# A change to a kernel

A Trainium2 kernel in raw Bass for eight cores. Each change is traced through the code before it is run; then its result is given, and at the end why.

## The reference

~~~python
import math
import jax, jax.numpy as jnp
from jax import lax
import numpy as np
D_MODEL = 1024
BATCH = 32
SEQ = 2048
DEPTH = 4
GRID_W = 64
ROPE_THETA = 10000.0
Q_BLOCK = 128
EPS = 1e-6
MLA_HEADS = 16
MLA_NOPE = 64
MLA_ROPE = 32
MLA_QK = MLA_NOPE + MLA_ROPE
MLA_V = 64
Q_LORA = 384
KV_LORA = 256
GQA_HEADS = 16
GQA_KV_HEADS = 4
GQA_GROUP = GQA_HEADS // GQA_KV_HEADS
GQA_HD = D_MODEL // GQA_HEADS
D_FF = ((8 * D_MODEL + 3 * 256 - 1) // (3 * 256)) * 256
N_MIXERS = 2
N_MLA_LAYERS = (DEPTH + 1) // 2
N_GQA_LAYERS = DEPTH // 2
kernel_name = "interleaved_mla_gqa_axial_swiglu_encoder"
def rmsnorm(x, g):
    xf = x.astype(jnp.float32)
    y = xf * lax.rsqrt(jnp.mean(xf * xf, axis=-1, keepdims=True) + EPS)
    return (y * g.astype(jnp.float32)).astype(x.dtype)
def grid_positions(seq_len):
    rows = seq_len // GRID_W
    row = jnp.repeat(jnp.arange(rows, dtype=jnp.int32), GRID_W)
    col = jnp.tile(jnp.arange(GRID_W, dtype=jnp.int32), rows)
    return row, col
def rope_table(pos, dim):
    inv = ROPE_THETA ** (-jnp.arange(0, dim, 2, dtype=jnp.float32) / dim)
    ang = pos.astype(jnp.float32)[:, None] * inv[None, :]
    return jnp.cos(ang), jnp.sin(ang)
def axial_tables(row, col, rot_dim):
    half = rot_dim // 2
    cr, sr = rope_table(row, half)
    cc, sc = rope_table(col, half)
    return (cr, sr, cc, sc)
def rope_1d(x, cos, sin):
    d2 = x.shape[-1] // 2
    x1, x2 = x[..., :d2], x[..., d2:]
    c = cos[:, None, :]
    s = sin[:, None, :]
    return jnp.concatenate([x1 * c - x2 * s, x2 * c + x1 * s], axis=-1)
def axial_rope(x, tabs):
    cr, sr, cc, sc = tabs
    half = x.shape[-1] // 2
    xf = x.astype(jnp.float32)
    out = jnp.concatenate([rope_1d(xf[..., :half], cr, sr),
                           rope_1d(xf[..., half:], cc, sc)], axis=-1)
    return out.astype(x.dtype)
def blocked_attention(q, k, v, scale):
    B, S, HKV, G, Dk = q.shape
    nb = S // Q_BLOCK
    qb = q.reshape(B, nb, Q_BLOCK, HKV, G, Dk).transpose(1, 0, 2, 3, 4, 5)
    def one_block(q_blk):
        s = jnp.einsum('bqkgd,bskd->bkgqs', q_blk, k,
                       preferred_element_type=jnp.float32) * scale
        p = jax.nn.softmax(s, axis=-1).astype(v.dtype)
        return jnp.einsum('bkgqs,bskd->bqkgd', p, v)
    out = lax.map(one_block, qb)
    Dv = v.shape[-1]
    return out.transpose(1, 0, 2, 3, 4, 5).reshape(B, S, HKV * G, Dv)
def mla_mixer(h, w_in, q_lora_norm, w_uq, kv_lora_norm, w_ukv, q_norm, k_norm, w_o, tabs):
    B, S, _ = h.shape
    lat = h @ w_in
    c_q = rmsnorm(lat[..., :Q_LORA], q_lora_norm)
    c_kv = rmsnorm(lat[..., Q_LORA:Q_LORA + KV_LORA], kv_lora_norm)
    k_r = lat[..., Q_LORA + KV_LORA:][:, :, None, :]
    q = (c_q @ w_uq).reshape(B, S, MLA_HEADS, MLA_QK)
    kv = (c_kv @ w_ukv).reshape(B, S, MLA_HEADS, MLA_NOPE + MLA_V)
    k_nope, v = kv[..., :MLA_NOPE], kv[..., MLA_NOPE:]
    q_nope = rmsnorm(q[..., :MLA_NOPE], q_norm[:MLA_NOPE])
    q_rope = axial_rope(rmsnorm(q[..., MLA_NOPE:], q_norm[MLA_NOPE:]), tabs)
    k_nope = rmsnorm(k_nope, k_norm[:MLA_NOPE])
    k_rope = axial_rope(rmsnorm(k_r, k_norm[MLA_NOPE:]), tabs)
    k_rope = jnp.broadcast_to(k_rope, (B, S, MLA_HEADS, MLA_ROPE))
    q_full = jnp.concatenate([q_nope, q_rope], axis=-1)[:, :, :, None, :]
    k_full = jnp.concatenate([k_nope, k_rope], axis=-1)
    o = blocked_attention(q_full, k_full, v, MLA_QK ** -0.5)
    return o.reshape(B, S, MLA_HEADS * MLA_V) @ w_o
def gqa_mixer(h, w_qkv, q_norm, k_norm, w_o, tabs):
    B, S, _ = h.shape
    qkv = h @ w_qkv
    nq = GQA_HEADS * GQA_HD
    nk = GQA_KV_HEADS * GQA_HD
    q = qkv[..., :nq].reshape(B, S, GQA_HEADS, GQA_HD)
    k = qkv[..., nq:nq + nk].reshape(B, S, GQA_KV_HEADS, GQA_HD)
    v = qkv[..., nq + nk:].reshape(B, S, GQA_KV_HEADS, GQA_HD)
    q = axial_rope(rmsnorm(q, q_norm), tabs)
    k = axial_rope(rmsnorm(k, k_norm), tabs)
    q = q.reshape(B, S, GQA_KV_HEADS, GQA_GROUP, GQA_HD)
    o = blocked_attention(q, k, v, GQA_HD ** -0.5)
    return o.reshape(B, S, GQA_HEADS * GQA_HD) @ w_o
def swiglu(h, w_gate_up, w_down):
    gu = h @ w_gate_up
    g, u = gu[..., :D_FF], gu[..., D_FF:]
    return (jax.nn.silu(g) * u) @ w_down
def setup_inputs(seed: int = 0) -> dict:
    key = jax.random.key(seed)
    ks = jax.random.split(key, 20)
    def w(k, shape, fan_in):
        return jax.random.normal(k, shape, jnp.float32) * (fan_in ** -0.5)
    def gain(k, shape):
        return 1.0 + 0.02 * jax.random.normal(k, shape, jnp.float32)
    LA, LB, L = N_MLA_LAYERS, N_GQA_LAYERS, DEPTH
    return {
        "x": jax.random.normal(ks[0], (BATCH, SEQ, D_MODEL), jnp.float32),
        "mla_norm": gain(ks[1], (LA, D_MODEL)),
        "mla_w_in": w(ks[2], (LA, D_MODEL, Q_LORA + KV_LORA + MLA_ROPE), D_MODEL),
        "mla_q_lora_norm": gain(ks[3], (LA, Q_LORA)),
        "mla_w_uq": w(ks[4], (LA, Q_LORA, MLA_HEADS * MLA_QK), Q_LORA),
        "mla_kv_lora_norm": gain(ks[5], (LA, KV_LORA)),
        "mla_w_ukv": w(ks[6], (LA, KV_LORA, MLA_HEADS * (MLA_NOPE + MLA_V)), KV_LORA),
        "mla_q_norm": gain(ks[7], (LA, MLA_QK)),
        "mla_k_norm": gain(ks[8], (LA, MLA_QK)),
        "mla_w_o": w(ks[9], (LA, MLA_HEADS * MLA_V, D_MODEL), MLA_HEADS * MLA_V),
        "gqa_norm": gain(ks[10], (LB, D_MODEL)),
        "gqa_w_qkv": w(ks[11], (LB, D_MODEL, (GQA_HEADS + 2 * GQA_KV_HEADS) * GQA_HD), D_MODEL),
        "gqa_q_norm": gain(ks[12], (LB, GQA_HD)),
        "gqa_k_norm": gain(ks[13], (LB, GQA_HD)),
        "gqa_w_o": w(ks[14], (LB, GQA_HEADS * GQA_HD, D_MODEL), GQA_HEADS * GQA_HD),
        "ffn_norm": gain(ks[15], (L, D_MODEL)),
        "ffn_w_gate_up": w(ks[16], (L, D_MODEL, 2 * D_FF), D_MODEL),
        "ffn_w_down": w(ks[17], (L, D_FF, D_MODEL), D_FF),
    }
def reference(x, mla_norm, mla_w_in, mla_q_lora_norm, mla_w_uq, mla_kv_lora_norm,
              mla_w_ukv, mla_q_norm, mla_k_norm, mla_w_o, gqa_norm, gqa_w_qkv,
              gqa_q_norm, gqa_k_norm, gqa_w_o, ffn_norm, ffn_w_gate_up, ffn_w_down):
    S = x.shape[1]
    row, col = grid_positions(S)
    mla_tabs = axial_tables(row, col, MLA_ROPE)
    gqa_tabs = axial_tables(row, col, GQA_HD)
    for i in range(DEPTH):
        j = i // N_MIXERS
        if i % N_MIXERS == 0:
            h = rmsnorm(x, mla_norm[j])
            x = x + mla_mixer(h, mla_w_in[j], mla_q_lora_norm[j], mla_w_uq[j],
                              mla_kv_lora_norm[j], mla_w_ukv[j], mla_q_norm[j],
                              mla_k_norm[j], mla_w_o[j], mla_tabs)
        else:
            h = rmsnorm(x, gqa_norm[j])
            x = x + gqa_mixer(h, gqa_w_qkv[j], gqa_q_norm[j], gqa_k_norm[j],
                              gqa_w_o[j], gqa_tabs)
        h = rmsnorm(x, ffn_norm[i])
        x = x + swiglu(h, ffn_w_gate_up[i], ffn_w_down[i])
    return x
~~~

## The kernel

This version passes the check below. Parts that the changes do not touch are left out, as marked.

~~~python
import numpy as np
import ml_dtypes
from contextlib import ExitStack
from itertools import chain
import concourse.bass as bass
import concourse.mybir as mybir
from concourse.bass_utils import run_bass_kernel_spmd
F32 = mybir.dt.float32
BF16 = mybir.dt.bfloat16
ALU = mybir.AluOpType
AF = mybir.ActivationFunctionType
D = 1024
S = 2048
NCORE = 8
DFF = 2816
NJ = DFF // 128
EPS = 1e-6
DEPTH = 4
EH = [0, 1, 2, 3, 8, 9, 10, 11]
OH = [4, 5, 6, 7, 12, 13, 14, 15]
M_IN = 0
M_KR = M_IN + 5 * 1024
M_ROPE = M_KR + 768
M_WO = M_ROPE + 4 * 2176
M_END = M_WO + 8 * 1024
G_K = 0
G_V = G_K + 2 * 1024
G_Q = G_V + 2 * 1024
G_WO = G_Q + 8 * 1024
G_END = G_WO + 8 * 1024
ATT_END = max(M_END, G_END)
FFN_GU = ATT_END
FFN_DN = FFN_GU + NJ * 2048
XL = FFN_DN + 8 * NJ * 128
def pair_off(p):
    return M_ROPE + (p // 2) * 2176 + 384 + (p % 2) * 896
def _pcols():
    off = 0
    cols = {}
# ... lines 40 to 51 left out
PCOL, NPAR = _pcols()
# ... lines 53 to 94 left out
def _host_layout(inp):
    wb = np.zeros((DEPTH, 128, XL), np.float32)
    par = np.zeros((128, NPAR), np.float32)
    def kc_slab(w, cols):
        k = w.shape[0] // 128
        return w[:, cols].reshape(k, 128, len(cols)).transpose(1, 0, 2).reshape(128, -1)
    def put(i, off, a):
        wb[i, :, off:off + a.shape[1]] = a
    ar = np.arange
    for i in range(DEPTH):
        j = i // 2
        if i % 2 == 0:
# ... lines 107 to 128 left out
            par[:, PCOL[("mla_qn", j)]] = np.tile(inp["mla_q_norm"][j][:64], 2)
            par[:, PCOL[("mla_qr", j)]] = np.tile(inp["mla_q_norm"][j][64:96], 4)
            par[:, PCOL[("mla_kn", j)]] = np.tile(inp["mla_k_norm"][j][:64], 2)
            par[64:96, PCOL[("mla_kr", j)]] = inp["mla_k_norm"][j][64:96]
        else:
# ... lines 134 to 144 left out
            par[:, PCOL[("gqa_q", j)]] = np.tile(inp["gqa_q_norm"][j], 2)
            par[:, PCOL[("gqa_k", j)]] = np.tile(inp["gqa_k_norm"][j], 2)
# ... lines 147 to 157 left out
    def __init__(self, name, excl=False):
        self.name = name
        self.w = None
        self.r = {}
        self.excl = excl
ENGS = ("pe", "act", "dve", "pool", "sp")
LIMIT = 16000
class Plan:
    def __init__(self):
        self.ops = {e: [] for e in ENGS}
        self.cnt = {e: 0 for e in ENGS}
        self.gen = {e: 0 for e in ENGS}
        self.waited = {e: {} for e in ENGS}
        self.dcnt = {}
        self.inckeys = []
        self._incset = set()
    def _addkey(self, k):
        if k not in self._incset:
            self._incset.add(k)
            self.inckeys.append(k)
# ... lines 178 to 218 left out
    def _mark(self, tk, reads, writes):
# ... lines 220 to 229 left out
        for b in writes:
            b.w = tk
            b.r = {}
    def op(self, eng, fn, reads=(), writes=(), signal=True):
        if any(b.excl for b in reads):
            writes = list(writes) + [b for b in reads if b.excl]
            reads = [b for b in reads if not b.excl]
        waits = self._need(eng, self._collect(reads, writes))
        if signal:
# ... lines 239 to 244 left out
            self._addkey(key)
            self.ops[eng].append((waits, fn, key, 1))
        else:
            g, c = self.gen[eng], self.cnt[eng]
# ... lines 249 to 251 left out
            tk = (("e", eng, g), c + 1)
            self.ops[eng].append((waits, fn, None, 0))
        self._mark(tk, reads, writes)
        return tk
    def dma(self, q, fn, semid, reads=(), writes=()):
        waits = self._need(q, self._collect(reads, writes))
        key = ("d", semid)
        self.dcnt[key] = self.dcnt.get(key, 0) + 16
        tk = (key, self.dcnt[key])
        self._addkey(key)
        self.ops[q].append((waits, fn, key, 16))
        self._mark(tk, reads, writes)
        return tk
    def last_tickets(self):
        tks = []
        for e in ("pe", "act", "dve", "pool"):
            if self.gen[e] > 0 or self.cnt[e] > 0:
                tks.append((("e", e, self.gen[e]), self.cnt[e]))
        return tks
    def barrier(self, extra=()):
        tks = self.last_tickets() + list(extra)
        for e in ENGS:
            waits = self._need(e, tks)
            if waits:
                self.ops[e].append((waits, None, None, 0))
    def wait_only(self, eng, tks):
        waits = self._need(eng, tks)
        if waits:
            self.ops[eng].append((waits, None, None, 0))
LAYERS = (0, 1, 2, 3)
MAIN_COST = {0: 2999.0, 1: 2768.0}
FILL_COST = 2112.0
class Banks:
    def __init__(self, items):
        self.free = list(items)
    def get(self):
        return self.free.pop(0)
    def put(self, b):
        self.free.append(b)
class WStream:
    def __init__(self, slots, bufs, fetch, pieces):
        self.slots = slots
        self.bufs = bufs
        self.fetch = fetch
        self.pieces = pieces
        self.n = len(slots)
        self.head = 0
        self.started = False
    def start(self):
        self.started = True
        for i in range(min(self.n, len(self.pieces))):
            self.fetch(i % self.n, self.pieces[i])
    def take(self):
        if not self.started:
            self.start()
        i = self.head
        self.head += 1
        return i
    def slot(self, i):
        return self.slots[i % self.n], self.bufs[i % self.n]
    def done(self, i):
        if i + self.n < len(self.pieces):
            self.fetch(i % self.n, self.pieces[i + self.n])
END = object()
def merge(gens):
    st = [[g, 0.0, w, None] for (g, w) in gens if g is not None]
    while st:
        st.sort(key=lambda s: s[1] / s[2])
        for s in st:
            if s[3] is not None:
                if not s[3]():
                    continue
                s[3] = None
            v = next(s[0], END)
            if v is END:
                st.remove(s)
            elif callable(v):
                s[3] = v
            else:
                s[1] += v or 0.0
            break
        else:
            raise RuntimeError("both streams wait")
def adv(g, n):
    for _ in range(n):
        v = next(g, END)
        if callable(v):
            yield v
            next(g, END)
def build_nc(n_seq=4, layers=LAYERS):
    nc = bass.Bass("TRN2", target_bir_lowering=False)
    xin = nc.dram_tensor("xT", [n_seq, D, S], F32, kind="ExternalInput").ap()
    wfp = nc.dram_tensor("wblob", [DEPTH, 128, XL], F32, kind="ExternalInput").ap()
    par_d = nc.dram_tensor("params", [128, NPAR], F32, kind="ExternalInput").ap()
    cm_d = nc.dram_tensor("cmat", [128, 640], BF16, kind="ExternalInput").ap()
    tab_d = nc.dram_tensor("tabs", [2, 4, 128, 1024], BF16, kind="ExternalInput").ap()
    wbf = nc.dram_tensor("wbf", [DEPTH, 128, XL], BF16, kind="Internal").ap()
    xres = nc.dram_tensor("xres", [n_seq, D, S], F32, kind="Internal").ap()
    yout = nc.dram_tensor("yT", [n_seq, D, S], F32, kind="ExternalOutput").ap()
    P = Plan()
    with ExitStack() as es:
        def sb(name, shape, dt):
            return es.enter_context(nc.sbuf_tensor(name, shape, dt))
        def ps(name, shape):
            return es.enter_context(nc.psum_tensor(name, shape, F32))
        NT = 72
        R = sb("R_sb", [128, NT * 512], BF16)
        V = sb("V_sb", [128, 2 * 16 * 192], BF16)
        XN = sb("XN_sb", [128, 8 * 512], F32)
        XRF = sb("XRF_sb", [128, 3 * 512], F32)
        HF = sb("HF_sb", [128, 8 * 512], BF16)
        ACTT = sb("ACT_sb", [128, NJ * 512], BF16)
        FW = sb("FW_sb", [128, 6 * 1408], BF16)
        AW = sb("AW_sb", [128, 4 * 1024], BF16)
        TAB = sb("TAB_sb", [128, 2 * 1024], BF16)
        PTT = sb("PT_sb", [128, 3 * 1024], BF16)
        CM = sb("CM_sb", [128, 640], BF16)
        PAR = sb("PAR_sb", [128, NPAR], F32)
        GS = sb("GS_sb", [128, 3 * 512], F32)
        SG = sb("SG_sb", [128, 3 * 512], F32)
        RSF = sb("RSF_sb", [128, 512], F32)
        RST = sb("RST_sb", [128, 2 * 512], F32)
        RQ = sb("RQ_sb", [128, 4 * 512], BF16)
        SQA = sb("SQA_sb", [128, 512], F32)
        SQN = sb("SQN_sb", [128, 512], BF16)
        SQT = sb("SQ_sb", [128, 2 * 512], BF16)
        QGT = sb("QG_sb", [128, 2 * 512], BF16)
        TA = sb("TA_sb", [128, 512], F32)
        TB = sb("TB_sb", [128, 512], F32)
        RDEN = sb("RDEN_sb", [128, 512], F32)
        psS = [ps("psS0", [128, 1024]), ps("psS1", [128, 1024])]
        psX = [ps(f"psX{i}", [128, 512]) for i in range(4)]
        def cols(t, i, n=512):
            return t[:, i * n:(i + 1) * n]
        tb_ = [Buf(f"t{i}") for i in range(NT)]
        vb = [[Buf(f"v{i}_{t}") for t in range(4)] for i in range(2)]
        xnb = [Buf(f"xn{i}") for i in range(8)]
        xrfb = [Buf(f"xrf{i}") for i in range(3)]
        hfb = [Buf(f"hf{i}") for i in range(8)]
# ... lines 391 to 394 left out
        ptb = [Buf(f"pt{i}") for i in range(3)]
        gsb = [Buf(f"gs{i}") for i in range(3)]
        sgb = [Buf(f"sg{i}") for i in range(3)]
        rsfb, tab_, tbb, rdb = Buf("rsf"), Buf("ta"), Buf("tb"), Buf("rden")
# ... lines 399 to 404 left out
        bS = [[Buf(f"S{i}{h}", True) for h in range(2)] for i in range(2)]
        xd = {(s_, kc, tt): Buf(f"xd{s_}_{kc}_{tt}") for s_ in range(n_seq) for kc in range(8) for tt in range(4)}
        wreg = {}
        SB = Banks([(psS[i][:, h * 512:(h + 1) * 512], bS[i][h]) for i in range(2) for h in range(2)])
        XB = Banks([(psX[i][:, :], Buf(f"X{i}", True)) for i in range(4)])
        def tile(i, r0=0, r1=128):
            return R[r0:r1, i * 512:(i + 1) * 512]
        def vview(p):
            return V[:, p * 3072:(p + 1) * 3072].rearrange("p (a c b) -> p a c b", c=3, b=64)
        ones_ap = CM[:, C_ONES:C_ONES + 128]
        def pcol(name, idx, k=0, R_=128, r0=0):
            c = PCOL[(name, idx)] + k
            return PAR[r0:R_, c:c + 1]
        def mm(out, lhsT, rhs, start, stop, reads, writes, signal):
            P.op("pe", lambda e: e.matmul(out, lhsT=lhsT, rhs=rhs, start=start, stop=stop), reads, writes, signal)
        def act(out, in_, func, reads, writes, scale=1.0, bias=0.0):
            P.op("act", lambda e: e.activation(out=out, in_=in_, func=func, bias=bias, scale=scale), reads, writes)
        def tt_(eng, out, in0, in1, op, reads, writes):
            P.op(eng, lambda e: e.tensor_tensor(out=out, in0=in0, in1=in1, op=op), reads, writes)
        def ts_(eng, out, in0, scalar, op, reads, writes):
            P.op(eng, lambda e: e.tensor_scalar(out=out, in0=in0, scalar1=scalar, scalar2=None, op0=op), reads, writes)
        def stt_(eng, out, in0, scalar, in1, reads, writes):
            P.op(eng, lambda e: e.scalar_tensor_tensor(out=out, in0=in0, scalar=scalar, in1=in1, op0=ALU.mult, op1=ALU.mult), reads, writes)
        def copy_(eng, out, in_, reads, writes):
            P.op(eng, lambda e: e.tensor_copy(out=out, in_=in_), reads, writes)
        def dma(q, out, in_, semid, reads, writes):
            P.dma(q, lambda e: e.dma_start(out=out, in_=in_), semid, reads, writes)
        def memset_(eng, out, v, writes):
            P.op(eng, lambda e: e.memset(out, v), [], writes)
        dma("sp", CM[:], cm_d, "cm", [], [cmb])
        dma("sp", PAR[:], par_d, "par", [], [parb])
        CH = 4096
        casts = []
        for li in layers:
# ... lines 439 to 442 left out
            for (rname, c0, c1) in regs + [("gu", FFN_GU, FFN_DN), ("dn", FFN_DN, XL)]:
# ... lines 444 to 448 left out
                rb.w = (("d", f"cast{li}{rname}"), 16 * len(spans))
        def cast_next(n=1):
            for _ in range(n):
                if casts:
                    li, rname, (c0, c1) = casts.pop(0)
                    if P.cnt["pe"]:
                        P.wait_only("pool", [(("e", "pe", P.gen["pe"]), P.cnt["pe"])])
                    dma("pool", wbf[li, :, c0:c1], wfp[li, :, c0:c1], f"cast{li}{rname}", [], [])
        cast_next(sum(1 for c in casts if c[0] == layers[0] and c[1] in ("in", "pair", "wo")))
        memset_("dve", V[:], 1.0, vb[0] + vb[1])
        stages = [(p * 2 + s_, li) for p in range(n_seq // 2) for li in layers for s_ in range(2)]
        last_li = layers[-1]
        fpieces, apieces = [], []
        for (sq_, li) in stages:
# ... lines 463 to 482 left out
        def fetch_into(sbt, width, bufs, name):
            def fetch(s_, piece):
                li, rn, off, n = piece
                dma("sp", sbt[:, s_ * width: s_ * width + n], wbf[li, :, off:off + n], f"{name}{s_}", [wreg[(li, rn)]], [bufs[s_]])
            return fetch
        fw = WStream([FW[:, i * 1408:(i + 1) * 1408] for i in range(6)], fwb, fetch_into(FW, 1408, fwb, "fw"), fpieces)
        aw = WStream([AW[:, i * 1024:(i + 1) * 1024] for i in range(4)], awb, fetch_into(AW, 1024, awb, "aw"), apieces)
        tok = set()
        lock = [False]
        def norm_gen(gname, gi, src, sq_, tt, need, hap, hbufs, rs, rsb, banks):
            yield lambda: not lock[0] and (need is None or need in tok)
            lock[0] = True
            for kc in range(8):
                dma("sp", cols(XN, kc), src[sq_, kc * 128:(kc + 1) * 128, tt * 512:(tt + 1) * 512], f"xn{kc}", [xd[(sq_, kc, tt)]], [xnb[kc]])
            yield None
            for kc in range(8):
                act(hap(kc), cols(XN, kc), AF.Square, [xnb[kc]], [hbufs[kc]])
                if kc:
                    src0, sb0 = (hap(0), hbufs[0]) if kc == 1 else (SQA[:], sqab)
                    dst0, db0 = (SQN[:], sqnb) if kc == 7 else (SQA[:], sqab)
                    tt_("pool", dst0, src0, hap(kc), ALU.add, [sb0, hbufs[kc]], [db0])
                yield None
            b = banks.get()
            mm(b[0], ones_ap, SQN[:], True, True, [sqnb, cmb], [b[1]], True)
            act(rs, b[0], AF.Ln, [b[1]], [rsb], scale=1.0 / D, bias=EPS)
            act(rs, rs, AF.Exp, [rsb], [rsb], scale=-0.5)
            banks.put(b)
            yield None
            for kc in range(8):
                stt_("dve", hap(kc), cols(XN, kc), pcol(gname, gi, kc), rs, [xnb[kc], rsb, parb], [hbufs[kc]])
                if kc == 7:
                    lock[0] = False
                yield None
        def h_tiles(k, tt):
            if stages[k][1] % 2 == 0:
                return [40 + c for c in range(8)] if tt == 0 else [c * 4 + tt - 1 for c in range(8)]
            if tt == 1:
                return [c * 4 + 2 for c in range(8)]
            base = (48, 0, 64, 56)[tt]
            return [base + c for c in range(8)]
        def main_norm(k, tt):
            sq_, li = stages[k]
            gname = "mla_norm" if li % 2 == 0 else "gqa_norm"
            first = li == layers[0]
            need = None if first else ("f", sq_, layers[layers.index(li) - 1], tt)
            ht = h_tiles(k, tt)
            return norm_gen(gname, li // 2, xin if first else xres, sq_, tt, need,
                            lambda kc: tile(ht[kc]), [tb_[i] for i in ht], RDEN[:], rdb, XB)
        class NormPipe:
            def __init__(self, k):
                self.n = 0
                self.gen = chain.from_iterable(main_norm(k, tt) for tt in range(4))
            def adv(self, n):
                for _ in range(n):
                    v = next(self.gen, END)
                    if callable(v):
                        yield v
                        next(self.gen, END)
                    self.n += 1
            def upto(self, n):
                if n > self.n:
                    yield from self.adv(n - self.n)
        pipes = {}
        def pipe(k):
            if k not in pipes and k < len(stages):
                pipes[k] = NormPipe(k)
            return pipes.get(k)
        def ffn_norm(k, tt):
            sq_, li = stages[k]
            return norm_gen("ffn_norm", li, xres, sq_, tt, ("a", sq_, li, tt),
                            lambda kc: cols(HF, kc), hfb, RSF[:], rsfb, XB)
        def ffn_stage(k):
            sq_, li = stages[k]
            last = li == last_li
            dst = yout if last else xres
            if k == 0:
                g = ffn_norm(0, 0)
                while True:
                    v = next(g, END)
                    if v is END:
                        break
                    yield v if callable(v) else 1.0
            def load_x(m, t):
                r = m % 3
                dma("sp", cols(XRF, r), xres[sq_, m * 128:(m + 1) * 128, t * 512:(t + 1) * 512], f"xrf{r}", [xd[(sq_, m, t)]], [xrfb[r]])
            pend = []
            def tick(n):
                for e_ in pend:
                    e_[0] -= n
                while pend and pend[0][0] <= 0:
                    pend.pop(0)[1]()
            def sig1(s_):
                act(cols(SG, s_), cols(GS, s_), AF.Exp, [gsb[s_]], [sgb[s_]], scale=-1.0)
            def sig2(s_):
                act(cols(SG, s_), cols(SG, s_), AF.Ln, [sgb[s_]], [sgb[s_]], bias=1.0)
                act(cols(SG, s_), cols(SG, s_), AF.Exp, [sgb[s_]], [sgb[s_]], scale=-1.0)
            def gmul(j, s_):
                tt_("pool", cols(ACTT, j), cols(GS, s_), cols(SG, s_), ALU.mult, [gsb[s_], sgb[s_]], [actb[j]])
            for t in range(4):
# ... lines 582 to 637 left out
                tok.add(("f", sq_, li, t))
        def cast_hook(k, u, kp):
            if kp != 4:
                return
            if k < 2:
                if u % (3 - k) == 0:
                    lim = layers[0] if k == 0 else layers[min(1, len(layers) - 1)]
                    if casts and casts[0][0] <= lim:
                        cast_next()
            elif u % 4 == 0 and casts and casts[0][0] <= layers[min(1 + k // 2, len(layers) - 1)]:
                cast_next()
        tabn = [0]
        def load_tab(kind, tt):
            r = tabn[0] % 2
            tabn[0] += 1
            dma("sp", cols(TAB, r, 1024), tab_d[kind, tt], f"tab{r}", [], [tabb[r]])
            return r
        def rope_tail(Rn, l, r, rot_ap, bones_ap, banks, outs):
            b2, b3 = banks.get(), banks.get()
            mm(b2[0][0:Rn, :], bones_ap, cols(SQT, l)[0:Rn, :], True, True, [sqb[l], cmb], [b2[1]], True)
            mm(b3[0][0:Rn, :], rot_ap, cols(QGT, l)[0:Rn, :], True, True, [qgb[l], cmb], [b3[1]], True)
            rs = cols(RST, l)
            act(rs[0:Rn, :], b2[0][0:Rn, :], AF.Ln, [b2[1]], [rstb[l]], bias=EPS)
            act(rs[0:Rn, :], rs[0:Rn, :], AF.Exp, [rstb[l]], [rstb[l]], scale=-0.5)
            tab = cols(TAB, r, 1024)
            tt_("dve", TA[0:Rn, :], cols(QGT, l)[0:Rn, :], tab[0:Rn, 0:512], ALU.mult, [qgb[l], tabb[r]], [tab_])
            tt_("dve", TB[0:Rn, :], b3[0][0:Rn, :], tab[0:Rn, 512:1024], ALU.mult, [b3[1], tabb[r]], [tbb])
            tt_("dve", TA[0:Rn, :], TA[0:Rn, :], TB[0:Rn, :], ALU.add, [tab_, tbb], [tab_])
            for (oap, obufs, r0, r1) in outs:
                tt_("dve", oap, TA[r0:r1, :], rs[r0:r1, :], ALU.mult, [tab_, rstb[l]], obufs)
            banks.put(b2)
            banks.put(b3)
        deferred = []
        def push_norm(bank, o0, oap, obufs, on_dve):
            d0 = 64 - o0
            rd = RDEN[o0:o0 + 64, :]
# ... lines 674 to 681 left out
            def fin():
                tt_("dve", oap, bank[0][o0:o0 + 64, :], rd, ALU.mult, [bank[1], rdb], obufs)
                XB.put(bank)
            deferred.append(fin)
        def attention(units, hook, scale, on_dve=False):
            n = len(units) * 8
            def qk(i):
                u = units[i // 8]
                s_ = i % 2
                for hh in range(2):
                    kt = 2 * (i % 8) + hh
                    k_ap, k_b = u["k"](kt)
                    q_ap, q_b = u["q"]
                    mm(psS[s_][:, hh * 512:(hh + 1) * 512], k_ap, q_ap, True, True, [k_b, q_b], [bS[s_][hh]], hh == 1)
                act(cols(PTT, i % 3, 1024), psS[s_][:, :], AF.Exp, [bS[s_][0], bS[s_][1]], [ptb[i % 3]], scale=scale)
            qk(0)
            yield 2.0
            ob = None
            for i in range(n + 1):
                if i + 1 < n:
                    qk(i + 1)
                    yield 2.0
                if i < n:
                    c = hook(i // 8, i % 8)
                    if c:
                        yield c
                if i:
                    u = units[(i - 1) // 8]
                    kp = (i - 1) % 8
                    if kp == 0:
                        ob = XB.get()
                    for hh in range(2):
                        kt = 2 * kp + hh
                        v_ap, v_b = u["v"](kt)
                        mm(ob[0], v_ap, cols(PTT, (i - 1) % 3, 1024)[:, hh * 512:(hh + 1) * 512], kt == 0, kt == 15, [ptb[(i - 1) % 3], v_b], [ob[1]], hh == 1)
                    for _ in range(2):
                        if deferred:
                            deferred.pop(0)()
                    if kp == 7:
                        push_norm(ob, u["o0"], u["out"][0], u["out"][1], on_dve)
                    yield 2.0
            while deferred:
                deferred.pop(0)()
        def wo_tile(m):
            return 32 + 2 * m if m < 4 else 48 + 2 * m
        def load_wo(li, m):
            base = wo_tile(m)
            off = (M_WO if li % 2 == 0 else G_WO) + m * 1024
            dma("sp", R[:, base * 512:base * 512 + 1024], wbf[li, :, off:off + 1024], f"wo{m}", [wreg[(li, "wo")]], [tb_[base], tb_[base + 1]])
        def wo_phase(k, otile):
            sq_, li = stages[k]
            nxt = pipe(k + 1)
            nsched = {0: 2, 1: 2, 2: 2, 3: 2, 6: 1, 8: 2, 9: 2, 10: 2, 11: 2, 29: 1, 30: 4, 31: 4}
            base2 = 40 if nxt is not None and stages[k + 1][1] % 2 == 1 else 48
            first = li == layers[0]
            src = xin if first else xres
            def xslot(g):
                r = g % 8
                i = 64 + 2 * r if r < 4 else base2 + 2 * (r - 4)
                return r, R[:, i * 512:(i + 2) * 512].bitcast(F32), [tb_[i], tb_[i + 1]]
            def load_x(g):
                tt, m = g // 8, g % 8
                r, xap, xb_ = xslot(g)
                dma("sp", xap, src[sq_, m * 128:(m + 1) * 128, tt * 512:(tt + 1) * 512], f"xrm{r}", [xd[(sq_, m, tt)]], xb_)
            for g in range(4):
                load_x(g)
            if nxt is not None:
                yield from nxt.adv(1)
            for g in range(32):
                tt, m = g // 8, g % 8
                if g + 4 < 32:
                    load_x(g + 4)
                wt = wo_tile(m)
                w = R[:, wt * 512:wt * 512 + 1024]
                b = SB.get()
                for c in range(8):
                    mm(b[0], w[:, c * 128:(c + 1) * 128], tile(otile(c, tt)), c == 0, c == 7, [tb_[wt], tb_[wt + 1], tb_[otile(c, tt)]], [b[1]], c == 7)
                    if c == 3:
                        yield 4.0
                r, xap, xb_ = xslot(g)
                tt_("dve", xap, xap, b[0], ALU.add, xb_ + [b[1]], xb_)
                SB.put(b)
                dma("sp", xres[sq_, m * 128:(m + 1) * 128, tt * 512:(tt + 1) * 512], xap, f"xsm{r}", xb_, [xd[(sq_, m, tt)]])
                if m == 7:
                    tok.add(("a", sq_, li, tt))
                if nxt is not None:
                    yield from nxt.adv(nsched.get(g, 0))
                yield 4.0
        def mla_stage(k):
# ... lines 771 to 774 left out
            def LAT(t, c):
                return 48 + 5 * t + c
# ... lines 777 to 781 left out
                def proj(b, nrow, wn):
                    pi = aw.take()
                    w, wbuf = aw.slot(pi)
                    for kc in range(8):
                        mm(b[0][0:nrow, :], w[:, kc * nrow:(kc + 1) * nrow], tile(ht[kc]), kc == 0, kc == 7, [wbuf, tb_[ht[kc]]], [b[1]], kc == 7)
                    aw.done(pi)
                def stat(c0, c1, l, width):
                    bs = XB.get()
                    for c in range(c0, c1):
                        mm(bs[0], ones_ap, tile(c * 4 + 3), c == c0, c == c1 - 1, [tb_[c * 4 + 3], cmb], [bs[1]], c == c1 - 1)
                    act(cols(RST, l), bs[0], AF.Ln, [bs[1]], [rstb[l]], scale=1.0 / width, bias=EPS)
                    act(cols(RST, l), cols(RST, l), AF.Exp, [rstb[l]], [rstb[l]], scale=-0.5)
                    XB.put(bs)
# ... lines 795 to 825 left out
            def piece(key):
                if key not in pidx:
                    pidx[key] = aw.take()
                return aw.slot(pidx[key])
            def pair(p):
                return piece(("p", p))
            qtab = {}
            def qproj(wk, o, qc, gname):
                w, wbuf = piece(wk)
                b = XB.get()
                for kc in range(3):
                    mm(b[0], w[:, o + kc * 128:o + kc * 128 + 128], tile(LAT(qc, kc)), kc == 0, kc == 2, [wbuf, tb_[LAT(qc, kc)]], [b[1]], kc == 2)
                act(cols(SQT, 0), b[0], AF.Square, [b[1]], [sqb[0]])
                ts_("dve", cols(QGT, 0), b[0], pcol(gname, j), ALU.mult, [b[1], parb], [qgb[0]])
                XB.put(b)
                return 3.0
            def r1(q, qc):
                qtab[0] = load_tab(0, qc)
                return qproj(("r", q), 0, qc, "mla_qr")
            def r2(q, qc):
                rope_tail(128, 0, qtab[0], CM[:, C_R32:C_R32 + 128], CM[:, C_B32:C_B32 + 128], XB,
                          [(cols(RQ, qc), [rqb[qc]], 0, 128)])
                if qc == 3:
                    aw.done(pidx[("r", q)])
                return 2.0
            def qtile(g, eo):
                return 68 + 2 * (g % 2) + eo
            def n1(g):
                return qproj(("p", g // 4), 0, g % 4, "mla_qn")
# ... lines 855 to 868 left out
            def qcopy(g):
                for eo in range(2):
                    hq = (2 * (g // 4) + eo) % 4
                    ti = qtile(g, eo)
                    copy_("dve", tile(ti, 64, 96), cols(RQ, g % 4)[32 * hq:32 * hq + 32, :], [rqb[g % 4]], [tb_[ti]])
            def k1(p, t):
                w, wbuf = pair(p)
                b = XB.get()
                for kc in range(2):
                    o = 384 + kc * 128
                    mm(b[0], w[:, o:o + 128], tile(LAT(t, 3 + kc)), kc == 0, kc == 1, [wbuf, tb_[LAT(t, 3 + kc)]], [b[1]], kc == 1)
                copy_("dve", cols(QGT, 1), b[0], [b[1]], [qgb[1]])
                XB.put(b)
                tt_("pool", cols(SQT, 1), cols(QGT, 1), cols(QGT, 1), ALU.mult, [qgb[1]], [sqb[1]])
                return 2.0
# ... lines 884 to 896 left out
            def vg(p, g):
                w, wbuf = pair(p)
                b = XB.get()
                for i in range(4):
                    for kc in range(2):
                        lt = LAT(g, 3 + kc)
                        mm(b[0][:, i * 128:(i + 1) * 128], tile(lt)[:, i * 128:(i + 1) * 128], w[:, 640 + kc * 128:768 + kc * 128],
                           kc == 0, kc == 1, [wbuf, tb_[lt]], [b[1]], i == 3 and kc == 1)
                copy_("dve", vview(p % 2)[:, 4 * g:4 * g + 4, 0:3:2, :], b[0].rearrange("p (a c b) -> p a c b", c=2, b=64), [b[1]], [vb[p % 2][g]])
                XB.put(b)
                return 4.0
# ... lines 908 to 910 left out
            while lane_a or lane_b or lane_c:
# ... lines 912 to 914 left out
                yield 8.0
            def mk_unit(u):
                g, eo = u // 2, u % 2
                p, qc = g // 4, g % 4
                h = 2 * p + eo
                qt = qtile(g, eo)
                vt = V[:, (p % 2) * 3072:(p % 2 + 1) * 3072]
                o0 = eo * 64
                return dict(
                    k=lambda kt: (tile(32 + 4 * (h % 4) + kt // 4, 0, 96)[:, (kt % 4) * 128:(kt % 4 + 1) * 128], tb_[32 + 4 * (h % 4) + kt // 4]),
                    q=(tile(qt, 0, 96), tb_[qt]),
                    v=lambda kt: (vt[:, kt * 192 + o0: kt * 192 + o0 + 128], vb[p % 2][kt // 4]),
                    o0=o0,
                    out=(tile(p * 4 + qc, o0, o0 + 64), [tb_[p * 4 + qc]]),
                )
            def hook(u, kp):
                c = 0.0
                cast_hook(k, u, kp)
                if kp == 0 and 56 <= u < 60:
                    load_wo(li, u - 56)
                elif kp in (2, 4, 6) and u == 62 or (u == 63 and kp == 0):
                    load_wo(li, 4 + (kp // 2 - 1 if u == 62 else 3))
                g, eo = u // 2, u % 2
                p, v = u // 8, u % 8
                if v == 0 and kp == 0 and p < 7:
                    if p % 2 == 1:
                        piece(("r", (p + 1) // 2))
                    pair(p + 1)
                if g + 1 < 32 and eo == 0:
                    if kp == 1:
                        c += n1(g + 1)
                    elif kp == 5:
                        c += n2(g + 1)
                if eo == 1 and kp in (1, 5):
                    rj = None
                    if p == 0 and v // 2 < 3:
                        rj = (0, v // 2 + 1)
                    elif p % 2 == 1 and p < 7:
                        rj = ((p + 1) // 2, v // 2)
                    if rj is not None:
                        c += (r1 if kp == 1 else r2)(*rj)
                if g + 1 < 32 and eo == 1 and kp == 6:
                    qcopy(g + 1)
                if p + 1 < 8:
                    if v < 4 and kp == 2:
                        c += k1(p + 1, v)
                    elif v < 4 and kp == 6:
                        c += k2(p + 1, v)
                    elif v >= 4 and kp == 3:
                        c += vg(p + 1, v - 4)
                return c
            yield from attention([mk_unit(u) for u in range(64)], hook, 96 ** -0.5, k == 0)
            yield from wo_phase(k, lambda c, tt: c * 4 + tt)
        def gqa_stage(k):
            sq_, li = stages[k]
            j = li // 2
            for s_ in range(4):
                r0 = 64 if s_ % 2 == 0 else 0
                memset_("dve", R[r0:r0 + 64, (32 + 4 * s_) * 512:(36 + 4 * s_) * 512], 0.0, [tb_[32 + 4 * s_ + i] for i in range(4)])
            nxt = pipe(k)
            yield from nxt.upto(27)
            for t in range(4):
                yield from nxt.upto(18 * (t + 1))
                ht = h_tiles(k, t)
                rtab = load_tab(1, t)
                def c1(l, gname):
                    pi = aw.take()
                    w, wbuf = aw.slot(pi)
                    b = SB.get()
                    for kc in range(8):
                        mm(b[0], w[:, kc * 128:(kc + 1) * 128], tile(ht[kc]), kc == 0, kc == 7, [wbuf, tb_[ht[kc]]], [b[1]], kc == 7)
                    aw.done(pi)
                    act(cols(SQT, l), b[0], AF.Square, [b[1]], [sqb[l]])
                    g_ap, qg = pcol(gname, j), cols(QGT, l)
                    P.op("act", lambda e: e.activation(out=qg, in_=b[0], func=AF.Identity, bias=0.0, scale=g_ap), [b[1], parb], [qgb[l]])
                    SB.put(b)
                def c2(l, outs):
                    rope_tail(128, l, rtab, CM[:, C_R128:C_R128 + 128], CM[:, C_B128:C_B128 + 128], SB, outs)
                def kouts(p):
                    return [(tile(32 + 4 * (2 * p + eo) + t, eo * 64, eo * 64 + 64), [tb_[32 + 4 * (2 * p + eo) + t]], eo * 64, eo * 64 + 64) for eo in range(2)]
                outs = [kouts(0), kouts(1)] + [[(tile(c * 4 + t), [tb_[c * 4 + t]], 0, 128)] for c in range(8)]
                for n in range(11):
                    if n < 10:
                        if n == 2:
                            pv = [aw.take(), aw.take()]
                            for i2 in range(2):
                                b = SB.get()
                                for i in range(2):
                                    i4 = i2 * 2 + i
# ... lines 1004 to 1015 left out
                        c1(n % 2, "gqa_k" if n < 2 else "gqa_q")
                        yield 8.0
                    if n >= 1:
                        c2((n - 1) % 2, outs[n - 1])
                        yield from nxt.adv({1: 1, 2: 2, 3: 2, 4: 2, 5: 2, 6: 1, 7: 2, 8: 2, 9: 2, 10: 2}[n])
                        yield 2.0
            def mk_unit(c, eo, qc):
                p = c // 4
                sl = 2 * p + eo
                o0 = eo * 64
                vt = V[:, p * 3072:(p + 1) * 3072]
                ti = c * 4 + qc
                return dict(
                    k=lambda kt: (tile(32 + 4 * sl + kt // 4)[:, (kt % 4) * 128:(kt % 4 + 1) * 128], tb_[32 + 4 * sl + kt // 4]),
                    q=(tile(ti), tb_[ti]),
                    v=lambda kt: (vt[:, kt * 192 + o0: kt * 192 + o0 + 128], vb[p][kt // 4]),
                    o0=o0,
                    out=(tile(ti, o0, o0 + 64), [tb_[ti]]),
                )
            units = [mk_unit(c, eo, qc) for c in range(8) for eo in range(2) for qc in range(4)]
            def hook(u, kp):
                cast_hook(k, u, kp)
                if kp == 0 and 40 <= u < 48:
                    load_wo(li, u - 40)
                return 0.0
            yield from attention(units, hook, 64 ** -0.5)
            yield from wo_phase(k, lambda c, tt: c * 4 + tt)
        P.barrier([(("d", "cm"), 16), (("d", "par"), 16)])
        ns = len(stages)
        for k in range(ns + 1):
            gens = []
            if k < ns:
                li = stages[k][1]
                gens.append(((mla_stage if li % 2 == 0 else gqa_stage)(k), MAIN_COST[li % 2]))
            if k > 0:
                gens.append((ffn_stage(k - 1), FILL_COST))
            merge(gens)
        P.wait_only("sp", [(("d", f"xsf{r}"), P.dcnt[("d", f"xsf{r}")]) for r in range(3)])
        sems = {}
        for k in P.inckeys:
            sems[k] = es.enter_context(nc.semaphore("s_" + "_".join(str(t) for t in k)))
        with nc.Block() as block:
            def replay(e, ops):
                for (waits, fn, inc, amt) in ops:
                    for (k, v) in waits:
                        e.wait_ge(sems[k], v)
                    if fn is not None:
                        ins = fn(e)
                        if inc is not None:
                            ins.then_inc(sems[inc], amt)
            @block.sync
            def _(e):
                replay(e, P.ops["sp"])
            @block.tensor
            def _(e):
                replay(e, P.ops["pe"])
            @block.scalar
            def _(e):
                replay(e, P.ops["act"])
            @block.vector
            def _(e):
                replay(e, P.ops["dve"])
            @block.gpsimd
            def _(e):
                replay(e, P.ops["pool"])
    return nc, P
_CONSTS = None
def kernel(**inputs):
# ... lines 1084 to 1087 left out
    if _CONSTS is None:
        _CONSTS = _host_consts()
# ... lines 1090 to 1098 left out
    outs = [np.asarray(r["yT"]).transpose(0, 2, 1) for r in res.results]
    return np.ascontiguousarray(np.concatenate(outs, axis=0)).astype(np.float32, copy=False)
~~~

## The check

Each version is built for the chip and then run in the instruction-level simulator with its race detector on. The run must end, and the outputs must be finite and agree with the reference within bounds. A version can fail by a data race, a semaphore race, a deadlock, NaN or inf, wrong values, a read of memory that it has not written, or a refusal by the build. The simulator fills memory that was never written with NaN and refuses most reads of bytes that still belong to an earlier tile.

## Change 1, to the kernel above

~~~diff
--- before.py
+++ after.py
@@ -489,8 +489,8 @@
         aw = WStream([AW[:, i * 1024:(i + 1) * 1024] for i in range(4)], awb, fetch_into(AW, 1024, awb, "aw"), apieces)
         tok = set()
         lock = [False]
-        def norm_gen(gname, gi, src, sq_, tt, need, hap, hbufs, rs, rsb, banks):
-            yield lambda: not lock[0] and (need is None or need in tok)
+        def norm_gen(gname, gi, src, sq_, tt, need, hap, hbufs, rs, rsb, banks, done=None):
+            yield lambda: not lock[0] and all(t_ in tok for t_ in need)
             lock[0] = True
             for kc in range(8):
                 dma("sp", cols(XN, kc), src[sq_, kc * 128:(kc + 1) * 128, tt * 512:(tt + 1) * 512], f"xn{kc}", [xd[(sq_, kc, tt)]], [xnb[kc]])
@@ -512,6 +512,7 @@
                 stt_("dve", hap(kc), cols(XN, kc), pcol(gname, gi, kc), rs, [xnb[kc], rsb, parb], [hbufs[kc]])
                 if kc == 7:
                     lock[0] = False
+                    tok.add(done)
                 yield None
         def h_tiles(k, tt):
             if stages[k][1] % 2 == 0:
@@ -524,7 +525,9 @@
             sq_, li = stages[k]
             gname = "mla_norm" if li % 2 == 0 else "gqa_norm"
             first = li == layers[0]
-            need = None if first else ("f", sq_, layers[layers.index(li) - 1], tt)
+            need = [] if first else [("f", sq_, layers[layers.index(li) - 1], tt)]
+            if tt == 1 and k > 1:
+                need.append(("fn", k - 1))
             ht = h_tiles(k, tt)
             return norm_gen(gname, li // 2, xin if first else xres, sq_, tt, need,
                             lambda kc: tile(ht[kc]), [tb_[i] for i in ht], RDEN[:], rdb, XB)
@@ -549,8 +552,8 @@
             return pipes.get(k)
         def ffn_norm(k, tt):
             sq_, li = stages[k]
-            return norm_gen("ffn_norm", li, xres, sq_, tt, ("a", sq_, li, tt),
-                            lambda kc: cols(HF, kc), hfb, RSF[:], rsfb, XB)
+            return norm_gen("ffn_norm", li, xres, sq_, tt, [("a", sq_, li, tt)],
+                            lambda kc: cols(HF, kc), hfb, RSF[:], rsfb, XB, ("fn", k) if tt == 0 else None)
         def ffn_stage(k):
             sq_, li = stages[k]
             last = li == last_li
@@ -722,17 +725,79 @@
                     yield 2.0
             while deferred:
                 deferred.pop(0)()
-        def wo_tile(m):
-            return 32 + 2 * m if m < 4 else 48 + 2 * m
-        def load_wo(li, m):
-            base = wo_tile(m)
+        def gqa_attention(k):
+            li = stages[k][1]
+            OU = R[:, 64 * 512:66 * 512].bitcast(F32)
+            oub = [tb_[64], tb_[65]]
+            P4 = [(cols(PTT, i, 1024), [ptb[i]]) for i in range(3)] + [(R[:, 66 * 512:68 * 512], [tb_[66], tb_[67]])]
+            n = 32 * 8
+            later = []
+            def qk(i):
+                c, qc = i // 32, (i // 8) % 4
+                p, ti = c // 4, c * 4 + qc
+                for hh in range(2):
+                    kt = 2 * (i % 8) + hh
+                    kti = 32 + 4 * p + kt // 4
+                    for eo in range(2):
+                        r0 = eo * 64
+                        mm(psS[hh][:, eo * 512:(eo + 1) * 512], tile(kti, r0, r0 + 64)[:, (kt % 4) * 128:(kt % 4 + 1) * 128],
+                           tile(ti, r0, r0 + 64), True, True, [tb_[kti], tb_[ti]], [bS[hh][eo]], eo == 1)
+                for hh in range(2):
+                    pt, pb = P4[2 * (i % 2) + hh]
+                    act(pt, psS[hh][:, :], AF.Exp, bS[hh], pb, scale=64 ** -0.5)
+            def finish(ob, ti):
+                for eo in range(2):
+                    o0, d0 = eo * 64, 64 - eo * 64
+                    copy_("dve", OU[o0:o0 + 64, :], ob[eo][0][o0:o0 + 64, :], [ob[eo][1]], oub)
+                    act(RDEN[o0:o0 + 64, :], ob[eo][0][d0:d0 + 64, :], AF.Ln, [ob[eo][1]], [rdb])
+                    XB.put(ob[eo])
+                later.append(lambda: act(RDEN[:], RDEN[:], AF.Exp, [rdb], [rdb], scale=-1.0))
+                later.append(lambda: tt_("dve", tile(ti), OU, RDEN[:], ALU.mult, oub + [rdb], [tb_[ti]]))
+            qk(0)
+            yield 3.0
+            ob = None
+            for i in range(n):
+                if i + 1 < n:
+                    qk(i + 1)
+                    yield 3.0
+                u, kp = i // 8, i % 8
+                cast_hook(k, 2 * u, kp)
+                if kp == 0 and 16 <= u < 24:
+                    load_wo(k, u - 16)
+                if later:
+                    later.pop(0)()
+                c, qc, kp = i // 32, u % 4, kp
+                p = c // 4
+                vt = V[:, p * 3072:(p + 1) * 3072]
+                if kp == 0:
+                    ob = [XB.get(), XB.get()]
+                for eo in range(2):
+                    for hh in range(2):
+                        kt = 2 * kp + hh
+                        pt, pb = P4[2 * (i % 2) + hh]
+                        mm(ob[eo][0], vt[:, kt * 192 + eo * 64:kt * 192 + eo * 64 + 128], pt[:, eo * 512:(eo + 1) * 512], kt == 0, kt == 15,
+                           pb + [vb[p][kt // 4]], [ob[eo][1]], hh == 1)
+                    yield 2.0
+                if kp == 7:
+                    finish(ob, c * 4 + qc)
+            while later:
+                later.pop(0)()
+        def wo_tile(k, m):
+            if stages[k][1] % 2 == 0:
+                lo = 32
+            else:
+                lo = 40 if k + 1 < len(stages) and stages[k + 1][1] % 2 == 1 else 48
+            return lo + 2 * m if m < 4 else 48 + 2 * m
+        def load_wo(k, m):
+            li = stages[k][1]
+            base = wo_tile(k, m)
             off = (M_WO if li % 2 == 0 else G_WO) + m * 1024
             dma("sp", R[:, base * 512:base * 512 + 1024], wbf[li, :, off:off + 1024], f"wo{m}", [wreg[(li, "wo")]], [tb_[base], tb_[base + 1]])
         def wo_phase(k, otile):
             sq_, li = stages[k]
             nxt = pipe(k + 1)
             nsched = {0: 2, 1: 2, 2: 2, 3: 2, 6: 1, 8: 2, 9: 2, 10: 2, 11: 2, 29: 1, 30: 4, 31: 4}
-            base2 = 40 if nxt is not None and stages[k + 1][1] % 2 == 1 else 48
+            base2 = 32 if li % 2 == 1 else 40 if nxt is not None and stages[k + 1][1] % 2 == 1 else 48
             first = li == layers[0]
             src = xin if first else xres
             def xslot(g):
@@ -751,7 +816,7 @@
                 tt, m = g // 8, g % 8
                 if g + 4 < 32:
                     load_x(g + 4)
-                wt = wo_tile(m)
+                wt = wo_tile(k, m)
                 w = R[:, wt * 512:wt * 512 + 1024]
                 b = SB.get()
                 for c in range(8):
@@ -931,9 +996,9 @@
                 c = 0.0
                 cast_hook(k, u, kp)
                 if kp == 0 and 56 <= u < 60:
-                    load_wo(li, u - 56)
+                    load_wo(k, u - 56)
                 elif kp in (2, 4, 6) and u == 62 or (u == 63 and kp == 0):
-                    load_wo(li, 4 + (kp // 2 - 1 if u == 62 else 3))
+                    load_wo(k, 4 + (kp // 2 - 1 if u == 62 else 3))
                 g, eo = u // 2, u % 2
                 p, v = u // 8, u % 8
                 if v == 0 and kp == 0 and p < 7:
@@ -968,9 +1033,6 @@
         def gqa_stage(k):
             sq_, li = stages[k]
             j = li // 2
-            for s_ in range(4):
-                r0 = 64 if s_ % 2 == 0 else 0
-                memset_("dve", R[r0:r0 + 64, (32 + 4 * s_) * 512:(36 + 4 * s_) * 512], 0.0, [tb_[32 + 4 * s_ + i] for i in range(4)])
             nxt = pipe(k)
             yield from nxt.upto(27)
             for t in range(4):
@@ -990,9 +1052,8 @@
                     SB.put(b)
                 def c2(l, outs):
                     rope_tail(128, l, rtab, CM[:, C_R128:C_R128 + 128], CM[:, C_B128:C_B128 + 128], SB, outs)
-                def kouts(p):
-                    return [(tile(32 + 4 * (2 * p + eo) + t, eo * 64, eo * 64 + 64), [tb_[32 + 4 * (2 * p + eo) + t]], eo * 64, eo * 64 + 64) for eo in range(2)]
-                outs = [kouts(0), kouts(1)] + [[(tile(c * 4 + t), [tb_[c * 4 + t]], 0, 128)] for c in range(8)]
+                outs = [[(tile(32 + 4 * p + t), [tb_[32 + 4 * p + t]], 0, 128)] for p in range(2)]
+                outs += [[(tile(c * 4 + t), [tb_[c * 4 + t]], 0, 128)] for c in range(8)]
                 for n in range(11):
                     if n < 10:
                         if n == 2:
@@ -1019,26 +1080,7 @@
                         c2((n - 1) % 2, outs[n - 1])
                         yield from nxt.adv({1: 1, 2: 2, 3: 2, 4: 2, 5: 2, 6: 1, 7: 2, 8: 2, 9: 2, 10: 2}[n])
                         yield 2.0
-            def mk_unit(c, eo, qc):
-                p = c // 4
-                sl = 2 * p + eo
-                o0 = eo * 64
-                vt = V[:, p * 3072:(p + 1) * 3072]
-                ti = c * 4 + qc
-                return dict(
-                    k=lambda kt: (tile(32 + 4 * sl + kt // 4)[:, (kt % 4) * 128:(kt % 4 + 1) * 128], tb_[32 + 4 * sl + kt // 4]),
-                    q=(tile(ti), tb_[ti]),
-                    v=lambda kt: (vt[:, kt * 192 + o0: kt * 192 + o0 + 128], vb[p][kt // 4]),
-                    o0=o0,
-                    out=(tile(ti, o0, o0 + 64), [tb_[ti]]),
-                )
-            units = [mk_unit(c, eo, qc) for c in range(8) for eo in range(2) for qc in range(4)]
-            def hook(u, kp):
-                cast_hook(k, u, kp)
-                if kp == 0 and 40 <= u < 48:
-                    load_wo(li, u - 40)
-                return 0.0
-            yield from attention(units, hook, 64 ** -0.5)
+            yield from gqa_attention(k)
             yield from wo_phase(k, lambda c, tt: c * 4 + tt)
         P.barrier([(("d", "cm"), 16), (("d", "par"), 16)])
         ns = len(stages)
@@ -1050,6 +1092,9 @@
             if k > 0:
                 gens.append((ffn_stage(k - 1), FILL_COST))
             merge(gens)
+            if k + 1 < ns:
+                while casts and casts[0][0] <= stages[k + 1][1]:
+                    cast_next()
         P.wait_only("sp", [(("d", f"xsf{r}"), P.dcnt[("d", f"xsf{r}")]) for r in range(3)])
         sems = {}
         for k in P.inckeys:
~~~

### Trace

1. Hunks in order.
 - norm_gen: `need` becomes a list; new `done`; token added at kc == 7.
 - main_norm: list; for tt == 1 and k > 1 also `("fn", k - 1)`.
 - ffn_norm: list, and `("fn", k)` for tt == 0.
 - New gqa_attention: both heads of a pair per step, K=64 operands, psS[0], psS[1], two XB banks, PT slots 0-2 plus tiles 66-67, OU on tiles 64-65.
 - wo_tile/load_wo take k; GQA wo tiles move; base2 is 32 for GQA.
 - MLA hook: load_wo(k, ...).
 - gqa_stage: memset of 32-47 removed, K written to tiles 32-39, old units and hook removed.
 - Main loop: casts flushed after each merge.

2. Does the new token leave both streams waiting? pipe(k) runs in wo_phase(k-1): adv(1), then 2+2+2+2, 1, 2+2+2+2, 1, 4, 4, which is 27 steps. One norm is 18 steps (1+8+1+8), so tt=0 ends at g=11 and tt=1 starts at g=29. It then needs ("fn", k-1), from ffn_norm(k-1, 0). That norm needs ("a", ..., 0), added at g=7, and the lock, released at g=11. `if k == 0: g = ffn_norm(0, 0)` shows that only stage 0 runs its first norm in its own stage, so ffn_stage(k-2), merged with main stage k-1, should carry ffn_norm(k-1, 0); those lines are left out. For k=1 no FFN runs and the token is not asked for; for k=2 ffn_stage(0) is merged. While main waits it holds neither lock nor SB bank (`SB.put(b)` precedes adv). The token also stops tt=1 from keeping the lock across the merge end, with the FFN still wanting it. On the printed lines it closes.

3. Is the score arithmetic the same? Before, head eo used slot 2p+eo with its 64 rows filled and the rest zero. Now tile 32+4p+t takes all 128 rope output rows, and matmul eo contracts rows eo*64 to eo*64+63 of K and Q. The dropped half multiplied zeros, so the removed memset has no remaining reader. c=0 reads tiles 32-35, c=4 reads 36-39; both pairs are written for all t before attention.

4. Can the row-tiled matmuls collide in PSUM? For hh=0, eo=0 writes psS[0] columns 0-511 and eo=1 columns 512-1023: 512 fp32 is 2 KiB, so two banks. hh=1 has psS[1]. The Trainium skill's PSUM page warns that different row tiles may not write one bank at once; here each row tile has its own bank. The next use of a bank waits for Exp, since bS is excl and the reads become writes.

5. Are the unsignalled tickets sound? In qk, eo=0 is unsignalled with ticket c+1, and eo=1 signals directly after, with no yield between. In PV, hh=0 is unsignalled and hh=1 signals; the yield comes after it. The tensor engine page states matmuls complete in program order, so ticket c+1 covers the earlier one.

6. P slots. i=0 writes P4[0], P4[1]; i=1 writes P4[2], P4[3]; trip 0 issues qk(1), then PV(0). Trip 1 issues qk(2) into 0 and 1, after PV(0) was recorded as their reader. Trip 255 issues no qk and reads 2 and 3. P4[3] is R columns 66*512 to 68*512, 1024 bf16, marked by tb_[66], tb_[67]. `pb + [vb[p][kt // 4]]` adds lists. Pass.

7. Does the finish divide the right rows? V per kt is [v0, ones, v1]. eo=0 takes columns 0-127: values in rows 0-63, sums in 64-127. eo=1 takes 64-191: sums in 0-63, values in 64-127. copy_ puts rows o0 in OU, Ln moves rows d0 to RDEN rows o0; all 128 rows of both are filled before the full-height Exp and multiply. DVE copy and ACT Ln share a bank, but the excl buffer orders them. Exp is issued one trip later, multiply two trips later, and the next finish is eight trips away; after trip 255 the while loop drains. The multiply overwrites Q tile c*4+qc, whose last qk was issued earlier and is tracked. main_norm also uses RDEN, but pipe(k) has reached 72 steps before attention and pipe(k+1) starts in wo_phase.

8. Does XB run dry? Two banks are held at kp 0-7 and both returned in finish before the next get. Old code also held two at a unit's start: the new ob and the bank awaiting fin. The norms get and put within one step. The FFN's own use is left out, but the peak from this side is equal.

9. Tile overlap in wo_phase. GQA before GQA: wo 40-47 and 56-63, x slots 64-71 and 32-39, next h at 48-55. GQA before MLA or last: wo 48-55 and 56-63, x slots the same, next h at 40-47. MLA: wo 32-39 and 56-63, x slots 40-47 or 48-55 as before. Disjoint. The g=29 norm writes c*4+2 or c*4 while tt=3 reads c*4+3.

10. Since wo tiles now move, is semaphore wo{m} incremented before the old wait is over? MLA to GQA, tile 40: the load waits for the x-slot store of g=28, hence DVE, hence PE at g=28, past the old wait at g=0. GQA to GQA, tile 48: the load waits for PE's projection reads of h, after the old wo matmuls. GQA to MLA, tile 32: MLA K reads on PE come between. xrm/xsm slots 4-7 on 32-39: the next stage writes K there, which waits for the stores. Ordered.

11. Casts. `2 * u` with u % 4 == 0 fires for even u, 16 times, as 64 units did before. Stages 2 and 3 give 32 calls, against a layer of about two dozen spans (the list is left out in part). The flush issues only what remains, on pool, waiting for PE tickets already issued, so the flush itself waits on nothing later in program order. load_wo's eight trips, u=16 to 23, fit below u=31.

12. Pacing: GQA attention now yields 768 + 1024 against about 2048, with MAIN_COST unchanged. This shifts the interleaving only; buffers and tokens still order it.

13. No fault is found. The riskiest new access is the two K=64 matmuls on different row tiles, closed by `psS[hh][:, eo * 512:(eo + 1) * 512]`; the remaining doubt is the unseen FFN lines behind the ("fn", k) token. The forecast is a pass.

Verdict before the run: it passes the check (chance of passing: 84 in 100).

### Result

The version passed the check.

## Why change 1 passed

A near version gave wrong values:

~~~text
output 0 (32, 2048, 1024): relative error 6.339e-02 (under 2e-2 is asked for); farthest at (12, 320, 179): -1.5174460411071777 for -0.9424516558647156
~~~

From that version to this one:

~~~diff
--- before.py
+++ after.py
@@ -757,31 +757,28 @@
             yield 3.0
             ob = None
-            for i in range(n + 1):
+            for i in range(n):
                 if i + 1 < n:
                     qk(i + 1)
                     yield 3.0
                 u, kp = i // 8, i % 8
-                if i < n:
-                    cast_hook(k, 2 * u, kp)
-                    if kp == 0 and 16 <= u < 24:
-                        load_wo(k, u - 16)
+                cast_hook(k, 2 * u, kp)
+                if kp == 0 and 16 <= u < 24:
+                    load_wo(k, u - 16)
                 if later:
                     later.pop(0)()
-                if i:
-                    j_ = i - 1
-                    c, qc, kq = j_ // 32, (j_ // 8) % 4, j_ % 8
-                    p = c // 4
-                    vt = V[:, p * 3072:(p + 1) * 3072]
-                    if kq == 0:
-                        ob = [XB.get(), XB.get()]
-                    for eo in range(2):
-                        for hh in range(2):
-                            kt = 2 * kq + hh
-                            pt, pb = P4[2 * (j_ % 2) + hh]
-                            mm(ob[eo][0], vt[:, kt * 192 + eo * 64:kt * 192 + eo * 64 + 128], pt[:, eo * 512:(eo + 1) * 512], kt == 0, kt == 15,
-                               pb + [vb[p][kt // 4]], [ob[eo][1]], hh == 1)
-                        yield 2.0
-                    if kq == 7:
-                        finish(ob, c * 4 + qc)
+                c, qc, kp = i // 32, u % 4, kp
+                p = c // 4
+                vt = V[:, p * 3072:(p + 1) * 3072]
+                if kp == 0:
+                    ob = [XB.get(), XB.get()]
+                for eo in range(2):
+                    for hh in range(2):
+                        kt = 2 * kp + hh
+                        pt, pb = P4[2 * (i % 2) + hh]
+                        mm(ob[eo][0], vt[:, kt * 192 + eo * 64:kt * 192 + eo * 64 + 128], pt[:, eo * 512:(eo + 1) * 512], kt == 0, kt == 15,
+                           pb + [vb[p][kt // 4]], [ob[eo][1]], hh == 1)
+                    yield 2.0
+                if kp == 7:
+                    finish(ob, c * 4 + qc)
             while later:
                 later.pop(0)()
@@ -1096,4 +1093,7 @@
                 gens.append((ffn_stage(k - 1), FILL_COST))
             merge(gens)
+            if k + 1 < ns:
+                while casts and casts[0][0] <= stages[k + 1][1]:
+                    cast_next()
         P.wait_only("sp", [(("d", f"xsf{r}"), P.dcnt[("d", f"xsf{r}")]) for r in range(3)])
         sems = {}
~~~

The easiest place to break was the life of the probability tiles. `pt, pb = P4[2 * (i % 2) + hh]` gives two generations of two tiles. `qk(i + 1)` runs first in each trip, so P of step i survives only if PV of step i comes in that same trip, which `for i in range(n):` with `pt, pb = P4[2 * (i % 2) + hh]` in the PV loop ensures. Trip 1 refills slots 0 and 1 after PV(0) was planned as their reader.

The near version ran PV one trip later, with `j_ = i - 1` and `P4[2 * (j_ % 2) + hh]`. At trip 1, `qk(2)` refilled slots 0 and 1 before PV(0) was planned. Trips 1 to 254 thus multiplied V of step i-1 by P of step i+1; only the last two of 256 steps were right. The ones columns summed the same wrong weights, so results stayed finite; the planner ordered each PV behind the later Exp, so a race report is not to be expected. That fits the message of relative error 6.339e-02.

The rule comes from the code: where `qk(i + 1)` runs first in each trip, a PV of step i-1 in that trip needs three generations, as `i % 3` gives `attention`. The cast flush also differs; its separate effect was not run, but the slot overwrite alone accounts for wrong values.

The trace in hindsight. The forecast was right. Step 6 decided it: trip 0 issues `qk(1)`, then PV(0), and `qk(2)` refills slots 0 and 1 only afterwards. Step 13 ranked the K=64 matmuls as the riskiest access instead, while the near version failed on the slots of step 6. Recounted: 27 steps of `nsched` with the first `adv(1)`, 18 per norm, 16 cast calls per GQA stage, and 768 + 1024 of yielded cost against 2048 all hold. Step 2 (who makes the `("fn", k)` token), step 8 (the FFN's banks) and step 11 (the span list) rested partly on left-out lines; the pass settles those doubts for the simulator, not for the chip.

To carry over. When a change moves a software-pipelined consumer one trip earlier or later, or changes the slot modulus, write out which step's data each slot holds when the consumer is planned. A dependency planner orders the overwrite and the late read without restoring the lost data.
